# A change to a kernel

A Trainium2 kernel in raw Bass. Each change is traced through the code before it is run; then its result is given, and at the end why.

## The inputs

From the reference program:

~~~python
D_MODEL = 1024
BATCH = 1
SEQ = 256
DEPTH = 2
GRID_W = 64
NA_HEADS = 8
NA_HEAD_DIM = 64
NA_WIDTH = NA_HEADS * NA_HEAD_DIM
NA_ROWS = 8
NA_COLS = 16
Q_BLOCK_COLS = 16
KEY_BAND_COLS = Q_BLOCK_COLS + NA_COLS
N_COL_BLOCKS = GRID_W // Q_BLOCK_COLS
F_GROUPS = 4
F_GROUP_DIM = 128
F_WIDTH = F_GROUPS * F_GROUP_DIM
IN_COLS = 3 * NA_WIDTH + F_WIDTH + 2 * D_MODEL
D_FF = 2816
RMS_EPS = 1e-6
HEAD_DIM = 64
ROT_DIM = HEAD_DIM // 4
ROPE_THETA = 500000.0
NORM_EPS = 1e-6
Q_BLOCK = 128
SB_HEADS = 4
NSA_HEADS = 8
NSA_GROUPS = 2
NSA_HPG = NSA_HEADS // NSA_GROUPS
NSA_CMP_LEN = 32
NSA_CMP_STRIDE = 16
NSA_CMP_HIDDEN = 2 * HEAD_DIM
NSA_SEL_LEN = 64
NSA_SEL_N = 16
NSA_WINDOW = 512
NSA_FORCED_SCORE = 1.0e4
DSA_HEADS = 4
DSA_IDX_HEADS = 8
DSA_IDX_DIM = 32
DSA_IDX_ROT = DSA_IDX_DIM // 4
DSA_TOPK = 256
SB_W = SB_HEADS * HEAD_DIM
NSA_QW = NSA_HEADS * HEAD_DIM
NSA_KVW = NSA_GROUPS * HEAD_DIM
DSA_QW = DSA_HEADS * HEAD_DIM
D_IN = sum(IN_WIDTHS)
def setup_inputs(seed=0):
    out = dict(first_inputs(seed))
    for name, value in second_inputs(seed + 1).items():
        if name != "x":
            out[name + "_2"] = value
    return out
def setup_inputs(seed=0):
    import zlib
    import numpy as np
    out = dict(_drawn_inputs(seed))
    spreads = {}
    factors = {'ffn1_norm_2': 3.031,
     'nsa_q_norm_2': 8.0,
     'nsa_k_norm_2': 8.0,
     'dsa_q_norm_2': 8.0,
     'dsa_k_norm_2': 8.0,
     'ffn2_norm_2': 4.496}
    for name, (base, spread) in spreads.items():
        noise = np.random.default_rng([zlib.crc32(name.encode()), seed]).standard_normal(out[name].shape)
        drawn = base * np.exp(spread * noise) if base else spread * noise
        out[name] = jnp.asarray(drawn.astype(out[name].dtype))
    for name, factor in factors.items():
        out[name] = (out[name] * factor).astype(out[name].dtype)
    return out
~~~

## The kernel

This version passes the check below. Parts that the changes do not touch are left out, as marked.

~~~python
from contextlib import ExitStack
import numpy as np
from concourse import mybir
F32 = mybir.dt.float32
F32R = mybir.dt.float32r
ACT = mybir.ActivationFunctionType
ALU = mybir.AluOpType
AX = mybir.AxisListType
P = 128
D = 1024
KD = D // P
T = 256
TT = T // P
DFF = 2816
# ... lines 15 to 25 left out
GRID_W, NA_ROWS, NA_COLS = 64, 8, 16
# ... lines 27 to 29 left out
SB_HEADS, NSA_HEADS, NSA_GROUPS, DSA_HEADS = 4, 8, 2, 4
IDX_HEADS, IDX_DIM, TOPK = 8, 32, 64
# ... lines 32 to 36 left out
class Stream:
# ... lines 38 to 51 left out
        at = slice(0, 2 * CH) if part == 0 else slice(2 * CH, SLOT)
# ... lines 53 to 67 left out
    def round_hi(self, act, part, base, slot, by=1, behind=2):
# ... lines 69 to 73 left out
    def round_half(self, act, base, slot, c, done, came=None):
# ... lines 75 to 80 left out
        at = slice(c * CH, (c + 1) * CH)
# ... lines 82 to 85 left out
    def rest(self, eng, part, slot, parity):
        eng.wait_ge(self.hi_done[part], slot + 1)
        eng.wait_ge(self.split[part], slot + 2)
        eng.tensor_tensor(
            self.lo[part][:, parity], self.raw[part][:, parity],
            self.hi[part][:, parity].bitcast(F32), ALU.subtract).then_inc(self.split[part], 1)
    def rest_half(self, eng, slot, parity, c, came, count, done):
        eng.wait_ge(came, count)
        eng.wait_ge(self.split[0], slot + 2)
        at = slice(c * CH, (c + 1) * CH)
        eng.tensor_tensor(
            self.lo[0][:, parity, at], self.raw[0][:, parity, at],
            self.hi[0][:, parity, at].bitcast(F32), ALU.subtract).then_inc(done, 1)
    def first_load(self, sp, piece, came):
        at = slice(piece * HALF, (piece + 1) * HALF)
        sp.dma_start(self.raw[0][:, 0, at], self.dram[0][:, at]).then_inc(came, 16)
    def second_load(self, sp, c, came):
        at = slice(c * CH, (c + 1) * CH)
# ... lines 104 to 106 left out
        at = slice(piece * HALF, (piece + 1) * HALF)
        self.nc.scalar.copy(self.hi[0][:, 0, at], self.raw[0][:, 0, at]).then_inc(done, 1)
    def first_lo(self, dve, piece, came, count, done):
        dve.wait_ge(came, count)
        at = slice(piece * HALF, (piece + 1) * HALF)
        dve.tensor_tensor(
            self.lo[0][:, 0, at], self.raw[0][:, 0, at],
            self.hi[0][:, 0, at].bitcast(F32), ALU.subtract).then_inc(done, 1)
# ... lines 115 to 117 left out
    def chunk(self, pe, base, slot, c):
        part = c // 2
        if c != 1:
            pe.wait_ge(self.split[part], base + slot + 3)
        return self.parts(slot, c)
    def parts(self, slot, c):
        part = c // 2
        at = slice((c % 2) * CH, (c % 2) * CH + CH)
# ... lines 126 to 131 left out
    def early_lo(self, dve, base, slot, done):
        dve.wait_ge(self.hi_done[0], base + slot + 1)
        dve.tensor_tensor(
            self.lo[0][:, 1 - slot % 2], self.raw[0][:, slot % 2],
            self.hi[0][:, 1 - slot % 2].bitcast(F32), ALU.subtract).then_inc(done, 1)
    def unsplit(self, pe, base, slot, c):
        part, parity = c // 2, slot % 2
        if c != 1:
            pe.wait_ge(self.loaded[part][parity], 8 * (base + slot - parity) + 16)
        at = slice((c % 2) * CH, (c % 2) * CH + CH)
        return self.raw[part][:, parity, at]
    def taken(self, last, c):
        last.then_inc(self.used[c // 2], 1)
# ... lines 145 to 151 left out
def masked_scores(nc, out, neg_max, scores, bias, scale):
    return nc.vector.tensor_tensor_reduce(out, scores, bias, scale, 3.0e38, ALU.add, ALU.min,
                                          neg_max)
class Marks:
    def __init__(self, sem, prefix, totals, before=None):
# ... lines 157 to 162 left out
    def inc(self, instruction, name):
        self.made[name] += 1
        instruction.then_inc(self.sem[name], 1)
    def need(self, eng, layer, name, k):
        eng.wait_ge(self.sem[name], self.first[name] + layer * self.totals[name] + k)
    def after(self, eng, name):
        eng.wait_ge(self.sem[name], self.first[name] + self.made[name])
# ... lines 170 to 207 left out
    s.py = [ps(f"ps_y{i}", [P, HALF], F32) for i in range(4)]
    s.pa = [ps(f"ps_aux{i}", [P, HALF], F32) for i in range(2)]
# ... lines 210 to 242 left out
    at = (c0 % 2) * T
# ... lines 244 to 251 left out
def root(s, n):
# ... lines 253 to 255 left out
        for j, bias in ((0, s.eps[:, 0:1]), (1, s.eps_square)):
# ... lines 257 to 261 left out
    else:
        nc.scalar.activation(s.rms[:, 0:TT], s.py[0][:, 0:TT], ACT.Sqrt, bias=s.eps[:, 0:1],
                             scale=1.0 / D).then_inc(s.rms_ready, 1)
def first_norm_rows(s, n):
# ... lines 266 to 268 left out
    s.nc.scalar.copy(s.first_rows, s.py[3][:, 0:T]).then_inc(s.rbc_ready, 1)
def joint_gains(s):
# ... lines 271 to 274 left out
    nc.vector.tensor_tensor(s.joint_weights[:, :, 1], s.fgain[:], s.fgain[:],
                            ALU.mult).then_inc(s.joint_ready, 1)
    dve.wait_ge(s.joint_ready, 1)
    nc.vector.tensor_scalar(s.joint_weights[:, :, 1], s.joint_weights[:, :, 1], EPS, None, ALU.add)
    nc.vector.tensor_tensor(s.gains[X2], s.fgain[:], s.par2_all[:, 0, 0:KD],
                            ALU.mult).then_inc(s.joint_ready, 1)
def rescale(s, n, k0, k1):
    dve = s.nc.vector
    dve.wait_ge(s.rbc_ready, spread_count(n) + 1)
    for k in range(k0, k1):
        s.nc.vector.scalar_tensor_tensor(s.x[:, k], s.x[:, k], s.fgain[:, k:k + 1],
                                         s.first_rows, ALU.mult, ALU.mult).then_inc(s.rescaled, 1)
def lead_scalar(s, w, base, slot0, n):
# ... lines 288 to 298 left out
    for k in range(KD):
        act.wait_ge(s.x_ready, NS * n + SUM_OF[k] + 1)
        nc.scalar.activation(s.xh[:, k], s.x[:, k], ACT.Copy,
                             scale=g[:, k:k + 1]).then_inc(s.xh_ready, 1)
        if k % 2 == 1:
            squares(s, n, k // 2)
def first_scalar(s, w):
    nc, act = s.nc, s.nc.scalar
    g = s.gains[0]
    def xh(k):
        act.wait_ge(s.x_came[k // 2], 16)
        nc.scalar.activation(s.xh[:, k], s.x[:, k], ACT.Copy,
                             scale=g[:, k:k + 1]).then_inc(s.xh_ready, 1)
# ... lines 312 to 330 left out
    base, slot, c, factor = came
# ... lines 332 to 339 left out
def enter(s, w, n, came):
# ... lines 341 to 346 left out
    def low(k):
        dve.wait_ge(s.xh_ready, KD * n + k + 1)
        nc.vector.scalar_tensor_tensor(s.xl[:, k], s.x[:, k], g[:, k:k + 1],
                                       s.xh[:, k].bitcast(F32), ALU.mult, ALU.subtract).then_inc(
# ... lines 351 to 362 left out
def first_enter(s, w):
    nc, dve = s.nc, s.nc.vector
    g = s.gains[0]
    def low(k):
        dve.wait_ge(s.xh_ready, k + 1)
        nc.vector.scalar_tensor_tensor(s.xl[:, k], s.x[:, k], g[:, k:k + 1],
                                       s.xh[:, k].bitcast(F32), ALU.mult, ALU.subtract).then_inc(
# ... lines 370 to 403 left out
def inverse(s, n):
    s.nc.vector.wait_ge(s.rms_ready, n + 1)
    width = 2 * TT if n == X2 else TT
    s.nc.vector.reciprocal(s.rcol[:, 0:width], s.rms[:, 0:width]).then_inc(s.rcol_ready, 1)
    s.nc.vector.wait_ge(s.rcol_ready, n + 1)
    s.nc.vector.tensor_copy(s.rcol_hi[:, 0:width], s.rcol[:, 0:width]).then_inc(s.rcol_rounded, 1)
    s.nc.vector.wait_ge(s.rcol_rounded, n + 1)
    s.nc.vector.tensor_tensor(s.rcol_lo[:, 0:width], s.rcol[:, 0:width],
                              s.rcol_hi[:, 0:width].bitcast(F32),
                              ALU.subtract).then_inc(s.rcol_split, 1)
def inverse_rows(s, n):
    s.nc.vector.wait_ge(s.rows_done, spread_count(n))
    s.nc.vector.tensor_copy(s.rbc[:], s.py[1][:, 0:T]).then_inc(s.rbc_ready, 1)
# ... lines 417 to 438 left out
def column_rows(s, bank, first):
    for i in range(TT):
        toks = bank[:, i * P:(i + 1) * P]
        col = slice(first + i, first + i + 1)
        s.nc.tensor.matmul(toks, s.rcol_lo[:, col].to_broadcast([P, P]), s.ident_r[:],
                           start=True, stop=False)
        last = s.nc.tensor.matmul(toks, s.rcol_hi[:, col].to_broadcast([P, P]), s.ident_r[:],
                                  start=False, stop=True)
# ... lines 447 to 464 left out
    last = nc.tensor.matmul(bank[:, 0:T], lo[:, cols], s.xh[:, k], start=False, stop=False)
    if k > 0:
        last = by_hi()
    return last
def both_high(s, bank, part, k, stop=False):
    return s.nc.tensor.matmul(bank[:], part[0][:, k * P:(k + 1) * P],
                              s.xlh[:, k].rearrange("p j t -> p (j t)"), start=k == 0, stop=stop)
def high_low(s, bank, part, k, stop=True):
# ... lines 473 to 483 left out
def ffn_up(s, w, base, slot):
    pe = s.nc.tensor
    gate, bank = w.parts(slot, 0), s.pj[slot % 2]
# ... lines 487 to 492 left out
        last = s.nc.tensor.matmul(bank[:, 0:T], gate[1][:, k * P:(k + 1) * P], s.xh[:, k],
                                  start=False, stop=k == KD - 1)
    w.taken(last, 0)
    up, bank = w.parts(slot, 1), s.pa[slot % 2]
# ... lines 497 to 500 left out
        last = s.nc.tensor.matmul(bank[:, 0:T], up[1][:, k * P:(k + 1) * P], s.xh[:, k],
                                  start=False, stop=k == KD - 1)
# ... lines 503 to 510 left out
        for bank, part in three:
# ... lines 512 to 516 left out
        for bank, part in three:
# ... lines 518 to 522 left out
        for bank, part in three:
# ... lines 524 to 526 left out
        last = high_low(s, s.pj[1], gate1, k)
# ... lines 528 to 556 left out
        last = high_low(s, s.pa[1], up1, k)
# ... lines 558 to 585 left out
    for pair in (4, 6):
# ... lines 587 to 599 left out
        last = low(s.pj[1], gate1, k)
# ... lines 601 to 609 left out
        last = low(s.pa[1], up1, k)
    w.taken(last, 1)
def ffn_down(s, w, base, slot, h_count, stop=False):
# ... lines 613 to 618 left out
        last = product(nc, y_region(s, c, c + 1), (hi[:, cols], lo[:, cols]),
                       (s.hh[:, par], s.hl[:, par]), False, stop and c % 2 == 1)
# ... lines 621 to 643 left out
        last = nc.tensor.matmul(y_region(s, c, c + 1), lo[:, c * P:(c + 1) * P], s.hh[:, par],
                                start=False, stop=False)
# ... lines 646 to 663 left out
        at = s.act[:, slot % 2]
# ... lines 665 to 683 left out
def ffn_vector(s, w, base, slot0, n, f, came):
# ... lines 685 to 691 left out
    def scale_gate(before, k, rows):
        p = k % 2
        dve.wait_ge(s.gate_added, c0 + before + k + 1)
        nc.vector.tensor_tensor(s.act[:, p], s.act[:, p], rows, ALU.mult).then_inc(
# ... lines 696 to 701 left out
    def scale_up(before, k, rows):
        p = k % 2
        dve.wait_ge(s.up_added, c0 + before + k + 1)
        nc.vector.tensor_tensor(s.hid[:, p], s.hid[:, p], rows, ALU.mult).then_inc(s.up_scaled, 1)
    def hidden(before, k):
# ... lines 707 to 709 left out
        nc.vector.tensor_tensor(s.hid[:, p], s.act[:, p], s.hid[:, p],
                                ALU.mult).then_inc(s.hid_done, 1)
# ... lines 712 to 714 left out
        nc.vector.tensor_tensor(s.hl[:, p], s.hid[:, p], s.hh[:, p].bitcast(F32),
                                ALU.subtract).then_inc(s.h_ready, 1)
# ... lines 717 to 778 left out
def normed_vector(s, mark, g, n, between=None):
    nc, dve = s.nc, s.nc.vector
    dve.wait_ge(s.rbc_ready, spread_count(n))
    def scale(p):
# ... lines 783 to 802 left out
def normed_scalar(s, mark, layer, p0=0, p1=KD // 2):
# ... lines 804 to 811 left out
MIX1_TOTALS = dict(
    v_ready=2, u_ready=2, q_hi=4, q_ready=4, k_hi=4, k_ready=4, dft1_done=4, dft1_ready=4, dft2_done=4,
    dft_hi=4, dft_ready=4, gate_ready=16, scores_done=JOBS1, biased=JOBS1,
    exp_ready=2 * JOBS1, inv_sum=JOBS1, probs_ready=JOBS1, probsT_done=JOBS1,
    probsT_ready=JOBS1, pv_done=JOBS1, o_hi=JOBS1, o_ready=JOBS1, sigmoid_ready=16, gated=8,
# ... lines 817 to 832 left out
    m.oh = sb("m1_attn_hi", [P, PAIRS, T], F32R)
    m.ol = sb("m1_attn_lo", [P, PAIRS, T], F32R)
    m.gate = s.over
    m.bias = sb("m1_rel_bias", [P, TT, NA_HEADS, T], F32)
    m.sc = sb("m1_scores", [P, 2, 2, T], F32)
    m.pT = sb("m1_probsT", [P, 2, 4, P], F32)
    m.nmax = sb("m1_neg_max", [P, 2, 2], F32)
    m.sum = sb("m1_exp_sum", [P, 2, 2], F32)
    m.inv = sb("m1_inv_exp_sum", [P, 2, 2], F32)
# ... lines 842 to 844 left out
def project(s, w, base, slot0, q, out, xn=None, between=None):
    nc, pe = s.nc, s.nc.tensor
    slot, c = slot0 + q // 3, q % 3
# ... lines 848 to 854 left out
        part = hi[:, k * P:(k + 1) * P]
# ... lines 856 to 862 left out
        last = nc.tensor.matmul(out, lo[:, k * P:(k + 1) * P], s.nh[:, k], start=False,
                                stop=k == KD - 1)
    w.taken(last, c)
def wide_part(s, w, base, slot0, q0, j, banks, xh, xl, n=None):
# ... lines 867 to 877 left out
def project_wide(s, w, base, slot0, q0, banks, xn=None):
# ... lines 879 to 900 left out
def mix1_tensor(s, m, mark, w, base, slot0, n, layer):
    nc, pe = s.nc, s.nc.tensor
    def need(name, k):
        mark.need(pe, layer, name, k)
# ... lines 905 to 936 left out
    def scores(job):
        pair, i = divmod(job, TT)
        if job >= 1:
            need("biased", job)
        toks = slice(i * P, (i + 1) * P)
        for q, k in ((m.qh, m.kl), (m.ql, m.kh), (m.qh, m.kh)):
            for e in range(2):
                rows = slice(e * DH, (e + 1) * DH)
                last = nc.tensor.matmul(s.py[e][:, 0:T], q[rows, pair, toks], k[rows, pair],
                                        start=k is m.kl, stop=q is m.qh and k is m.kh)
        mark.inc(last, "scores_done")
    def gate(idx):
        if idx >= 2:
            need("gate_ready", idx - 1)
        project(s, w, base, slot0, Q_GATE + idx, s.pj[idx % 2][:, 0:T])
    def turn(job):
        b = job % 2
        need("probs_ready", job + 1)
        if job >= 2:
            need("probsT_ready", job - 1)
        else:
            need("dft_ready", job + 1)
        for e in range(2):
            for kc in range(TT):
                last = nc.tensor.transpose(s.py[2 + b][:, (e * 2 + kc) * P:(e * 2 + kc + 1) * P],
                                           m.sc[:, b, e, kc * P:(kc + 1) * P], s.ident[:])
        mark.inc(last, "probsT_done")
    def values(job):
        pair, b = job // TT, job % 2
        need("probsT_ready", job + 1)
        if job >= 2:
            need("o_ready", job - 1)
        elif job == 0:
            need("dft_ready", 4)
        for e in range(2):
            head = 2 * pair + e
            for kc in range(TT):
                last = nc.tensor.matmul(s.pa[b][e * DH:(e + 1) * DH, 0:P],
                                        m.v[:, kc, head * DH:(head + 1) * DH],
                                        m.pT[:, b, e * 2 + kc], start=kc == 0, stop=kc == TT - 1)
        mark.inc(last, "pv_done")
    def branch(c, j):
        q = Q_Y + c
        hi, lo = w.chunk(pe, base, slot0 + q // 3, q % 3)
        h_, l_ = ((m.oh, m.ol), (m.fh, m.fl))[j]
        for k in range(PAIRS):
            if c == 0 and j == 0:
                need("o_ready", TT * (k + 1))
            cols = slice((j * PAIRS + k) * P, (j * PAIRS + k + 1) * P)
            last = product(nc, s.pj[c % 2][:, j * T:(j + 1) * T], (hi[:, cols], lo[:, cols]),
                           (h_[:, k], l_[:, k]), k == 0, k == PAIRS - 1)
        if j == 0:
            w.taken(last, q % 3)
# ... lines 990 to 992 left out
    for job in range(JOBS1):
# ... lines 994 to 1013 left out
def mix1_scalar(s, m, mark, w, base, slot0, n, layer):
    nc, act = s.nc, s.nc.scalar
    def need(name, k):
        mark.need(act, layer, name, k)
# ... lines 1018 to 1034 left out
    for i in range(TT):
        mark.inc(nc.scalar.activation(m.u[:, i], s.py[2 + i][:], ACT.Copy,
                                      scale=s.rcol[:, i:i + 1]), "u_ready")
# ... lines 1038 to 1047 left out
    def gate(idx):
        q = Q_GATE + idx
        feed(q)
        w.wait_taken(act, base, slot0 + q // 3, q % 3)
        mark.inc(nc.scalar.copy(m.gate[:, idx // 2, idx % 2], s.pj[idx % 2][:, 0:T]), "gate_ready")
    def sigmoid(c):
        for j in range(2):
            need("gate_ready", 2 * c + j + 1)
            col = 3 * KD + j * KD + c
            mark.inc(nc.scalar.activation(m.gate[:, c, j], m.gate[:, c, j], ACT.Sigmoid,
                                          bias=s.par1_all[:, layer, col:col + 1]),
                     "sigmoid_ready")
    def exponent(job):
        need("biased", job + 1)
        b = job % 2
        for e in range(2):
            mark.inc(nc.scalar.activation(m.sc[:, b, e], m.sc[:, b, e], ACT.Exp, scale=-1.0,
                                          bias=m.nmax[:, b, e:e + 1],
                                          accum_out=m.sum[:, b, e:e + 1]), "exp_ready")
    for job in range(JOBS1 + 1):
# ... lines 1068 to 1093 left out
def mix1_vector(s, m, mark, w, base, slot0, n, layer):
    nc, dve = s.nc, s.nc.vector
    def need(name, k):
        mark.need(dve, layer, name, k)
# ... lines 1098 to 1134 left out
    for job in range(JOBS1 + 2):
        b = job % 2
        if job < JOBS1:
            pair, i = divmod(job, TT)
# ... lines 1139 to 1156 left out
        if job >= 2:
# ... lines 1158 to 1160 left out
            oh, ol = m.oh[:, (job - 2) // TT, toks], m.ol[:, (job - 2) // TT, toks]
            mark.inc(nc.vector.tensor_copy(oh, s.pa[b][:, 0:P]), "o_hi")
# ... lines 1163 to 1167 left out
    def gated(c):
# ... lines 1169 to 1187 left out
        for part, slot in MERGE1_LOWS.get(c, ()):
# ... lines 1189 to 1197 left out
GATES = 3 * KD
P2_SBQ, P2_WIDE, P2_CMP, P2_REST, P2_G0, P2_Y = 0, 4, 20, 24, 26, 50
P2_GATE = list(range(P2_G0, P2_Y))
# ... lines 1201 to 1204 left out
NG = NSA_HEADS + DSA_HEADS + 2 * NSA_GROUPS + 1
NORM_W = NG * DH
ZN_DV, ZN_NVW = NORM_W, NORM_W + DH
ZN_W = ZN_NVW + NSA_GROUPS * DH
ZI_IK, ZI_IW, ZI_GATE, ZI_NVS, ZI_DK = 256, 288, 296, 320, 448
NQ_W, ROT = NSA_HEADS * DH, DH // 4
KD_AT = (NSA_HEADS + DSA_HEADS) * DH
NKV = 2 * NSA_GROUPS + 1
SBW = T + P
REPLACED = -3.0e38
NSA_JOBS = [(p, i, br) for p in range(NSA_HEADS // 2) for i in range(TT) for br in (1, 2)]
DSA_JOBS = [(p, i, 3) for p in range(DSA_HEADS // 2) for i in range(TT)]
JOBS = NSA_JOBS + DSA_JOBS
GROUPS = [(p, i) for p in range((NSA_HEADS + DSA_HEADS) // 2) for i in range(TT)]
# ... lines 1219 to 1242 stand in the diff
    xg_done=1, xb_ready=1, gate_ready=24, hid_ready=2,
    part_ready=1, sum_done=1, silu_exp=1, cmp2_done=1, kc_raw=1, square_ready=4, ms_ready=2, root_ready=2, vec_step=64,
    iq_turned=1, iqd_ready=1, k_turned=1, q_turned=1, k_ready=1, kc_dup=1, iqT_done=1, ikT_done=1,
    iqT_ready=1, ikT_ready=1, qT_done=3, qT_ready=3, kT_done=3, kT_ready=3, kcT_done=1,
    kcT_ready=1, vbd_ready=1, gate_exp=1, gate_sig=1, idx_done=2, relu_ready=8, acc_ready=16,
    dbias_ready=2, cs_done=1, cs_ready=1, cexp_ready=1, cp_ready=1, pcT_done=1, pcT_ready=1,
    scores_done=20, biased=20, exp_ready=40, inv_sum=20,
    probs_ready=20, probsT_done=20, probsT_ready=20, pv_done=20, o_hi=12, o_ready=12,
    sigmoid_ready=KD + 1, gated=16, summed=16, m_hi=8, m_ready=8, xn_raw=4, xn_hi=4, xn_ready=4)
PAR2 = NORM_W + DH + 2 * DH + 2 * (CMP_LEN // 2)
def mix2_state(sb, s):
# ... lines 1254 to 1261 left out
    oh = sb("m2_attn_hi", [P, 8, T], F32R)
    ol = sb("m2_attn_lo", [P, 8, T], F32R)
# ... lines 1264 to 1270 left out
    m.oh = oh
    m.ol = ol
# ... lines 1273 to 1287 left out
    m.gate = ([s.squares[:].rearrange("p i d -> p (i d)")[:, g * T:] for g in range(8)]
             + [s.over[:].rearrange("p k j t -> p (k j t)")[:, g * T:] for g in range(16)])
    m.part = s.act[:, 0]
# ... lines 1291 to 1299 left out
    m.turn = [m.qT[:, j] for j in range(4)]
# ... lines 1301 to 1303 left out
    m.scs = (sc[:, 0], sc[:, 1], zv[:, 0])
    m.dbias = s.act
    m.m8 = sb("m2_top8", [P, 8], F32)
    m.iws = sb("m2_index_w", [P, TT, IDX_HEADS], F32)
    m.gsig = sb("m2_branch_gates", [P, TT, 3 * NSA_HEADS], F32)
    m.cs = sk[:, 1].rearrange("p (i h c) -> p i h c", i=TT, c=CB)
    m.cmx = sb("m2_cmp_max", [P, 2, TT * NSA_HEADS], F32)
    m.nmax = sb("m2_neg_max", [P, 2, 2], F32)
    m.sum = sb("m2_exp_sum", [P, 2, 2], F32)
    m.inv = sb("m2_inv_exp_sum", [P, 2, 2], F32)
# ... lines 1314 to 1316 left out
    m.causal = sb("m2_causal", [P, TT, T], F32)
# ... lines 1318 to 1325 left out
def mix2_tensor(s, m, mark, w, base, slot0, n, layer):
    nc, pe = s.nc, s.nc.tensor
    def need(name, k):
        mark.need(pe, layer, name, k)
    def gate(g, between=None):
        if g < 2:
            need("dm_ready", 3 + g)
        else:
            need("gate_ready", g - 1)
        if g == 0:
            need("ikT_ready", 1)
        project(s, w, base, slot0, P2_GATE[g], s.pj[g % 2][:, 0:T], between=between)
# ... lines 1338 to 1351 left out
        sp, bank = m.sw[:, h % 2], s.pj[h % 2]
# ... lines 1353 to 1388 left out
        last = raw_part(k0, k, s.pa[0])
# ... lines 1390 to 1402 left out
    for a in range(2):
        for g in range(NSA_GROUPS):
            at = T + (a * NSA_GROUPS + g) * DH
            for i in range(TT):
                for e in range(2):
                    col = (a * NSA_GROUPS + g) * P + i * DH
# ... lines 1409 to 1421 left out
        slot, c = slot0 + q // 3, q % 3
# ... lines 1423 to 1446 left out
        last = nc.tensor.transpose(s.pj[0][:, i * P:(i + 1) * P],
                                   m.ikdup[:, i].rearrange("p e d -> p (e d)"), s.ident[:])
# ... lines 1449 to 1457 left out
    width = ZN_W - NORM_W
# ... lines 1459 to 1477 left out
    def index(i):
        kw = (i + 1) * P
# ... lines 1480 to 1507 left out
    def turn_queries():
        need("q_turned", 1)
        for c3, bank in enumerate((3, 0, 1)):
# ... lines 1511 to 1514 left out
            for cc in range(2):
                c = 2 * c3 + cc
                for i in range(TT):
                    last = nc.tensor.transpose(s.py[bank][:, cc * T + i * P:cc * T + (i + 1) * P],
                                               m.zn[:, i, c * P:(c + 1) * P], s.ident[:])
            mark.inc(last, "qT_done")
    gate(3, turn_queries)
# ... lines 1522 to 1525 left out
    for i in range(TT):
        for p in range(NSA_HEADS // 2):
            last = nc.tensor.matmul(s.pa[0][:, i * P + p * 2 * CB:i * P + (p + 1) * 2 * CB],
                                    m.qT[:, p, i * P:(i + 1) * P],
                                    m.kcbd[:, p // 2].rearrange("p e c -> p (e c)"))
    mark.inc(last, "cs_done")
    need("kT_ready", 3)
    need("qT_ready", 3)
# ... lines 1534 to 1549 stand in the diff
            last = nc.tensor.transpose(s.pa[0][:, i * P:(i + 1) * P],
                                       m.cs[:, i].rearrange("p h c -> p (h c)"), s.ident[:])
        mark.inc(last, "pcT_done")
    def values(job0):
        pair = job0 // 2
        if pair == 0:
            need("cs_ready", 1)
            need("pcT_ready", 1)
        else:
            need("o_ready", pair)
        for job in (job0, job0 + 1):
            p, i, br = JOBS[job]
            out = out_bank(s, job0)[:, (job % 2 if br == 3 else 0) * P:][:, 0:P]
            if br == 1:
                nc.tensor.matmul(out, m.vbd[:, 2 * p:2 * p + 2].rearrange("p h d -> p (h d)"),
                                 m.pcT[:, i * P:(i + 1) * P], start=True, stop=False)
            need("probsT_ready", job + 1)
            for e in range(2):
                for kc in range(i + 1):
                    v = {1: m.zi[:, kc, ZI_NVS + p // 2 * DH:][:, 0:DH],
                         2: m.zn[:, kc, ZN_NVW + p // 2 * DH:][:, 0:DH],
                         3: m.zn[:, kc, ZN_DV:ZN_DV + DH]}[br]
                    last = nc.tensor.matmul(out[e * DH:(e + 1) * DH], v,
                                            m.pT[:, job % 2, e * (i + 1) + kc],
                                            start=br == 3 and kc == 0, stop=kc == i and br != 1)
            mark.inc(last, "pv_done")
    def scores(job):
        p, i, br = JOBS[job]
        if job >= 2:
            need("biased", job - 1)
        kv = {1: p // 2, 2: NSA_GROUPS + p // 2, 3: NKV - 1}[br]
        qc = p + (NSA_HEADS // 2 if br == 3 else 0)
        for e in range(2):
            rows = slice(e * DH, (e + 1) * DH)
# ... lines 1584 to 1612 stand in the diff
                   else s.pa[c % 2][:, 0:T])
# ... lines 1614 to 1620 stand in the diff
    fed = [6]
    def need(name, k):
        mark.need(act, layer, name, k)
    def chunk(q, wait=True):
        while fed[0] <= q:
            part, slot = (1, fed[0] // 3 + 1) if fed[0] % 3 == 0 else (0, fed[0] // 3 + 2)
            if fed[0] % 3 == 2 and slot == REST_SLOT:
                w.early_hi(act, base, slot0 + slot)
            elif fed[0] % 3 != 1 and (part, slot) not in UNSPLIT:
                w.round_hi(act, part, base, slot0 + slot, 1 + UNSPLIT_AFTER.get((part, slot), 0),
                           1 if (part, slot) == (0, REST_SLOT + 1) else 2)
            fed[0] += 1
        if wait:
            w.wait_taken(act, base, slot0 + q // 3, q % 3)
    def gate_out(g):
        q = P2_GATE[g]
        w.wait_taken(act, base, slot0 + q // 3, q % 3)
        mark.inc(nc.scalar.copy(m.gate[g][:, 0:T], s.pj[g % 2][:, 0:T]), "gate_ready")
    def gate(g):
        chunk(P2_GATE[g], False)
        gate_out(g)
    def wide(b, dests):
# ... lines 1643 to 1646 left out
        for i in range(TT):
            bank = s.py[2 * (b % 2) + i]
            if b == 0:
                mark.inc(nc.scalar.activation(dests[i], bank[:], ACT.Copy,
                                              scale=s.rcol[:, i:i + 1]), "wide_ready")
# ... lines 1652 to 1734 left out
    for c3, bank in enumerate((3, 0, 1)):
        if c3 == 2:
            w.wait_taken(act, base, slot0 + P2_GATE[3] // 3, P2_GATE[3] % 3)
            mark.inc(nc.scalar.copy(m.gate[3][:, 0:T], s.pj[1][:, 0:T]), "gate_ready")
        need("qT_done", c3 + 1)
        mark.inc(nc.scalar.copy(m.qT[:, 2 * c3:2 * c3 + 2].rearrange("p a t -> p (a t)"),
                                s.py[bank][:]), "qT_ready")
    chunk(P2_GATE[3], False)
    need("cs_ready", 1)
    mark.inc(nc.scalar.activation(m.cs[:], m.cs[:], ACT.Exp), "cexp_ready")
    def sigmoids(c):
        need("gate_ready", 3 * c + 3)
        for g, width in ((3 * c, 3),) if c != 2 else ((6, 2), (8, 1)):
            at = m.gate[g][:, 0:width * T]
            mark.inc(nc.scalar.activation(at, at, ACT.Sigmoid), "sigmoid_ready")
    def turned(job):
        if job >= 2:
            need("pv_done", job - 1)
# ... lines 1753 to 1779 stand in the diff
    for c in range(KD):
        need("summed", 2 * c + 2)
        mark.inc(nc.scalar.copy(s.nh[:, c], m.m[c]), "m_hi")
        if c + 2 < KD:
            sigmoids(c + 2)
        if c in MERGE2_CASTS:
# ... lines 1786 to 1788 left out
def mix2_vector(s, m, mark, w, base, slot0, n, layer):
    nc, dve = s.nc, s.nc.vector
    def need(name, k):
        mark.need(dve, layer, name, k)
    def step(ins):
        mark.inc(ins, "vec_step")
        mark.after(dve, "vec_step")
    def after(name):
        mark.after(dve, name)
# ... lines 1798 to 1813 left out
    for j, slot, c in ((1, 1, 0), (0, 0, 2)):
# ... lines 1815 to 1852 left out
    def turn(x, half, cos, sin, name, bufs):
        shape = list(x.shape[:-1]) + [half]
        x1, x2 = x[..., 0:half], x[..., half:2 * half]
        size = 1
        for dim in shape[1:]:
            size *= dim
        t = []
        for buf in bufs:
            flat = buf[:, 0:size]
            t.append(flat.rearrange("p (i g f) -> p i g f", i=shape[1], f=half) if len(shape) == 4
                     else flat)
        for out, a, table in ((t[0], x1, cos), (t[1], x2, sin), (t[2], x2, cos), (t[3], x1, sin)):
            last = nc.vector.tensor_tensor(out, a, table.to_broadcast(shape), ALU.mult)
        step(last)
        nc.vector.tensor_tensor(x1, t[0], t[1], ALU.subtract)
        mark.inc(nc.vector.tensor_tensor(x2, t[2], t[3], ALU.add), name)
# ... lines 1869 to 1873 left out
        shape = [P, TT, h1 - h0, width]
# ... lines 1875 to 1892 left out
    for at, g in ((KD_AT, gq), (keys, gdq), (last_key, gq)):
        n_heads = 4 if at == KD_AT else 1
        k = m.par[:, at:at + n_heads * DH].rearrange("p (g f) -> p g f", f=DH)[:, :, ROT:DH]
        last = nc.vector.tensor_tensor(
            k, k, g.rearrange("p (g f) -> p g f", g=1)[:, :, ROT:DH].to_broadcast(
                [P, n_heads, DH - ROT]), ALU.mult)
# ... lines 1899 to 1952 left out
    def accumulate(i, h):
        kw = (i + 1) * P
# ... lines 1955 to 1957 left out
        at = cq * kw + (0 if i else e % 2 * T)
# ... lines 1959 to 1985 left out
    qscale = m.stat[:, 1].rearrange("p (i g) -> p i g", i=TT)
# ... lines 1987 to 2001 left out
        last = nc.vector.tensor_copy(m.kcbd[rows, :, e],
                                     s.pa[1][rows, 0:2 * CB].rearrange("p (g c) -> p g c", c=CB))
# ... lines 2004 to 2006 left out
    def sort_round(i, r):
        kw = (i + 1) * P
        acc, work, causal = m.acc[:, i, 0:kw], m.work[:, i, 0:kw], m.causal[:, i, 0:kw]
# ... lines 2010 to 2029 left out
    step(nc.vector.tensor_tensor(
        m.cs[:], m.cmask[:].rearrange("p i (h c) -> p i h c", h=1).to_broadcast(
            [P, TT, NSA_HEADS, CB]), m.cs[:], ALU.subtract))
    def over_keys(x):
        return x.rearrange("p (n c) -> p n c", c=1).to_broadcast([P, TT * NSA_HEADS, CB])
    step(nc.vector.tensor_reduce(m.cmx[:, 0], cs, AX.X, ALU.max))
    step(nc.vector.tensor_scalar(m.cmx[:, 0], m.cmx[:, 0], 0.1 * MASKED, None, ALU.max))
    mark.inc(nc.vector.tensor_tensor(cs, cs, over_keys(m.cmx[:, 0]), ALU.subtract), "cs_ready")
    def compressed():
        need("cexp_ready", 1)
        step(nc.vector.tensor_reduce(m.cmx[:, 1], cs, AX.X, ALU.add))
        step(nc.vector.tensor_scalar(m.cmx[:, 1], m.cmx[:, 1], 1e-30, None, ALU.max))
        step(nc.vector.reciprocal(m.cmx[:, 1], m.cmx[:, 1]))
        after("gate_sig")
        g0 = m.gsig[:].rearrange("p i (h r) -> p i h r", r=3)[:, :, :, 0]
# ... lines 2045 to 2106 stand in the diff
        need("m_hi", c + 1)
        mark.inc(nc.vector.tensor_tensor(s.nl[:, c], m.m[c], s.nh[:, c].bitcast(F32),
                                         ALU.subtract), "m_ready")
    low(0, 18)
    for c in range(KD):
# ... lines 2112 to 2114 left out
        mark.inc(nc.vector.tensor_tensor(m.gy[:, b].rearrange("p j t -> p (j t)"), m.gate[g][:, 0:2 * T],
                                         s.pj[b][:], ALU.mult), "gated")
        mark.inc(nc.vector.tensor_tensor(m.gz[:, b, 0], m.gate[g + 2][:, 0:T], s.pa[b][:, 0:T],
                                         ALU.mult), "gated")
        need("gated", 2 * c + 1)
# ... lines 2120 to 2125 left out
        for part, slot in MERGE2_LOWS.get(c, ()):
# ... lines 2127 to 2144 left out
def build(nc, a):
    with ExitStack() as ctx:
# ... lines 2147 to 2192 left out
        def _(sp):
# ... lines 2194 to 2203 left out
            for layer in range(LAYERS):
# ... lines 2205 to 2208 left out
                sp.dma_start(m1.bias[:], a["rel_bias"][layer]).then_inc(s.mixer_loaded, 16)
# ... lines 2210 to 2302 left out
def ffn_chunks(w_in, w_out):
    gate, up, down = columns(w_in[:, :DFF]), columns(w_in[:, DFF:]), row_chunks(w_out)
# ... lines 2305 to 2314 left out
def relative_bias(rpb):
# ... lines 2316 to 2318 left out
    inside = (c[None, :] >= start[:, None]) & (c[None, :] < start[:, None] + NA_COLS)
# ... lines 2320 to 2332 left out
def mix2_chunks(w_in, w_gate, w1, br_a, br_b, br_c, w_out):
# ... lines 2334 to 2338 left out
    rest = cat(dv, nvw)
    width = rest.shape[1]
    rest = rest.reshape(2, 4, P, width).transpose(0, 2, 1, 3).reshape(2, P, 4 * width)
# ... lines 2342 to 2353 left out
def rope_table(pos, rot):
    inv = np.float32(500000.0) ** (-np.arange(0, rot, 2, dtype=np.float32) / np.float32(rot))
    ang = pos.astype(np.float32)[:, None] * inv[None, :]
    return np.stack([np.cos(ang), np.sin(ang)], axis=1)
def block2_constants():
# ... lines 2359 to 2366 left out
    return dict(
        causal=tiles(mask(t[None, :] <= t[:, None])),
# ... lines 2369 to 2390 left out
    for n, chunk in enumerate(chunks):
# ... lines 2392 to 2416 left out
~~~

## The check

Each version is built for the chip and then run in the instruction-level simulator with its race detector on. The run must end, and the outputs must be finite and agree with the reference within bounds. A version can fail by a data race, a semaphore race, a deadlock, NaN or inf, wrong values, a read of memory that it has not written, or a refusal by the build. The simulator fills memory that was never written with NaN and refuses most reads of bytes that still belong to an earlier tile.

## Change 1, to the kernel above

~~~diff
--- before.py
+++ after.py
@@ -1219,24 +1219,20 @@
 def job_group(job):
     p, i, br = JOBS[job]
     return (p + (NSA_HEADS // 2 if br == 3 else 0)) * TT + i
-VALUES_AT = {(job | 1) + 2 if job < len(JOBS) - 2 else len(JOBS): job for job in range(0, len(JOBS), 2)}
-LAST_STEP = len(JOBS)
+TWOS = len(JOBS) // 2
 def score_bank(s, job, e):
-    pair = ((s.py[0], s.py[1]), (s.py[3], s.pa[1]))[job % 2]
-    return pair[e][:, 0:(JOBS[job][1] + 1) * P]
+    at = job % 2 * T
+    return s.py[e][:, at:at + (JOBS[job][1] + 1) * P]
 def out_bank(s, job):
     return s.pa[job // (len(JOBS) - 2)]
-GATE_AT = dict(zip(list(range(18)) + [19, 20], range(4, GATES)))
-TURN_LAG = 2
+LOOP_GATE = GATES - len(JOBS)
 MERGE2_CASTS = {0: (1, 18), 1: (0, 19), 3: (1, 19), 4: (0, 20), 5: (1, 20), 6: (0, 21), 7: (1, 21)}
 MERGE2_LOWS = {2: ((1, 18),), 3: ((0, 19),), 6: ((1, 19), (0, 20))}
 MERGED_LOWS = {1: 0, 2: 1, 5: 2, 7: 3}
-PCT_AT = 2
-GATE_SPLIT = len(JOBS) - 2
-SORT_AT = sorted([*range(1, 16), 9])
-BACK_AT = {1: 10, **{step + 2: P2_GATE[g] // 3 + 1 for step, g in GATE_AT.items()
-                     if P2_GATE[g] % 3 == 2}}
-FRONT_AT = {step + 1: slot + 1 for step, slot in BACK_AT.items()}
+SORTS = (1, 2, 2, 2, 3, 2, 2, 2)
+def lows_before(two):
+    last = P2_GATE[LOOP_GATE] + 2 * two + 3
+    return [(q % 3 // 2, q // 3) for q in (last - 1, last) if q % 3 != 1]
 MIX2_TOTALS = dict(
     sk_ready=2, wide_ready=10, z_done=4, zm_ready=4, abs_ready=4, e_ready=4,
     l_ready=4, sp_ready=4, d_done=4, dm_ready=4, w_ready=4, osb_done=2, osb_hi=2, osb_ready=2,
@@ -1534,16 +1530,14 @@
     def turn(job):
         i = JOBS[job][1]
         need("probs_ready", job + 1)
-        if job >= 1:
-            need("probsT_ready", job)
+        if job >= 2:
+            need("probsT_ready", job - 1)
         for e in range(2):
             for kc in range(i + 1):
                 j = e * (i + 1) + kc
-                last = nc.tensor.transpose(s.py[2][:, j * P:(j + 1) * P],
+                last = nc.tensor.transpose(s.py[2 + job % 2][:, j * P:(j + 1) * P],
                                            m.scs[job % 3][:, j * P:(j + 1) * P], s.ident[:])
         mark.inc(last, "probsT_done")
-    def turn_last():
-        turn(len(JOBS) - 1)
     def turn_compressed():
         need("cp_ready", 1)
         for i in range(TT):
@@ -1584,29 +1578,10 @@
             last = nc.tensor.matmul(score_bank(s, job, e), m.qT[rows, qc, i * P:(i + 1) * P],
                                     m.kbd[rows, kv, e, 0:(i + 1) * P])
         mark.inc(last, "scores_done")
-    def turn_before_last():
-        turn(len(JOBS) - 1 - TURN_LAG)
-    inside = {PCT_AT: turn_compressed, GATE_SPLIT: turn_before_last, LAST_STEP: turn_last}
-    for step in range(LAST_STEP + 1):
-        if step % 2 == 0 and step < len(JOBS):
-            scores(step)
-            scores(step + 1)
-        if step >= TURN_LAG and step != len(JOBS) - 1:
-            turn(step - TURN_LAG)
-        if step == GATE_SPLIT:
-            gate(GATE_AT[step + 1], inside[step])
-        elif step in GATE_AT and step != GATE_SPLIT + 1:
-            gate(GATE_AT[step], inside.get(step))
-        if step in VALUES_AT:
-            values(VALUES_AT[step])
-    for c in range(KD):
+    def branch(c, ks):
         q = P2_Y + c
-        if c < 2:
-            need("gate_ready", GATES - 1 + c)
-        else:
-            need("gated", 2 * (c - 1))
         hi, lo = w.chunk(pe, base, slot0 + q // 3, q % 3)
-        for k in range(8):
+        for k in ks:
             if c == 0 and k >= 2:
                 need("o_ready", {6: 11, 7: 12}.get(k, 2 * (k - 1)))
             out = (s.pj[c % 2][:, 0:T] if k < 2 else s.pj[c % 2][:, T:2 * T] if k < 6
@@ -1614,7 +1589,33 @@
             cols = slice(k * P, (k + 1) * P)
             last = product(nc, out, (hi[:, cols], lo[:, cols]), (m.oh[:, k], m.ol[:, k]),
                            k in (0, 2, 6), k in (1, 5, 7))
-        w.taken(last, q % 3)
+        if ks[-1] == 7:
+            w.taken(last, q % 3)
+    for two in range(TWOS):
+        if two >= 2:
+            values(2 * two - 4)
+        scores(2 * two)
+        scores(2 * two + 1)
+        if two >= 1:
+            turn(2 * two - 2)
+            turn(2 * two - 1)
+        if two == 1:
+            turn_compressed()
+        gate(LOOP_GATE + 2 * two)
+        gate(LOOP_GATE + 2 * two + 1)
+    values(2 * TWOS - 4)
+    turn(2 * TWOS - 2)
+    turn(2 * TWOS - 1)
+    need("gate_ready", GATES - 1)
+    branch(0, range(6))
+    values(2 * TWOS - 2)
+    need("gate_ready", GATES)
+    branch(1, range(6))
+    branch(0, (6, 7))
+    branch(1, (6, 7))
+    for c in range(2, KD):
+        need("gated", 2 * (c - 1))
+        branch(c, range(8))
     project_out(s, s.nh, s.nl, w, base, slot0, P2_O, mark, layer)
 def mix2_scalar(s, m, mark, w, base, slot0, n, layer):
     nc, act = s.nc, s.nc.scalar
@@ -1753,27 +1754,26 @@
         b, width = job % 2, 2 * (JOBS[job][1] + 1)
         need("probsT_done", job + 1)
         mark.inc(nc.scalar.copy(m.pT[:, b, 0:width].rearrange("p j q -> p (j q)"),
-                                s.py[2][:, 0:width * P]), "probsT_ready")
-    for step in range(LAST_STEP + TURN_LAG):
-        if step == PCT_AT + 1:
+                                s.py[2 + b][:, 0:width * P]), "probsT_ready")
+    def exponents(job):
+        b, kw = job % 2, (JOBS[job][1] + 1) * P
+        need("biased", job + 1)
+        for e in range(2):
+            at = m.scs[job % 3][:, e * kw:(e + 1) * kw]
+            mark.inc(nc.scalar.activation(at, at, ACT.Exp, scale=-1.0, bias=m.nmax[:, b, e:e + 1],
+                                          accum_out=m.sum[:, b, e:e + 1]), "exp_ready")
+    for two in range(TWOS + 1):
+        if two >= 1:
+            turned(2 * two - 2)
+            turned(2 * two - 1)
+        if two == 1:
             need("pcT_done", 1)
             mark.inc(nc.scalar.copy(m.pcT[:], s.pa[0][:, 0:T]), "pcT_ready")
-        if TURN_LAG <= step <= LAST_STEP:
-            turned(step - TURN_LAG)
-        if step == LAST_STEP:
-            chunk(P2_GATE[GATE_AT[step - 1]], False)
-            turned(len(JOBS) - 1)
-        if step < len(JOBS):
-            b, kw = step % 2, (JOBS[step][1] + 1) * P
-            need("biased", step + 1)
-            for e in range(2):
-                at = m.scs[step % 3][:, e * kw:(e + 1) * kw]
-                mark.inc(nc.scalar.activation(at, at, ACT.Exp, scale=-1.0, bias=m.nmax[:, b, e:e + 1],
-                                              accum_out=m.sum[:, b, e:e + 1]), "exp_ready")
-        if step == len(JOBS) - 1:
-            gate_out(GATE_AT[step])
-        elif step in GATE_AT:
-            gate(GATE_AT[step])
+        if two < TWOS:
+            exponents(2 * two)
+            exponents(2 * two + 1)
+            gate(LOOP_GATE + 2 * two)
+            gate(LOOP_GATE + 2 * two + 1)
     w.round_hi(act, 0, base, slot0 + 18)
     sigmoids(0)
     sigmoids(1)
@@ -2045,62 +2045,64 @@
         mx = m.cmx[:, 1].rearrange("p (i h) -> p i h", i=TT)
         step(nc.vector.tensor_tensor(mx, mx, g0, ALU.mult))
         mark.inc(nc.vector.tensor_tensor(cs, cs, over_keys(m.cmx[:, 1]), ALU.mult), "cp_ready")
-    assert len(SORT_AT) == TT * (TOPK // 8) and SORT_AT[-1] < len(NSA_JOBS)
-    for step_at in range(LAST_STEP + 3):
-        if step_at < len(JOBS):
-            job = step_at
-            p, i, br = JOBS[job]
-            b, kw = job % 2, (i + 1) * P
-            if job == len(NSA_JOBS):
-                after("dbias_ready")
-            need("scores_done", job + 1)
-            if job >= 3:
-                need("probsT_done", job - 2)
-            bias = (m.dbias if br == 3 else m.causal)[:, i, 0:kw]
-            head = 2 * p + (NSA_HEADS if br == 3 else 0)
-            if job == 0:
-                after("acc_ready")
-            for e in range(2):
-                at = slice(e * kw, (e + 1) * kw)
-                last = masked_scores(nc, m.scs[job % 3][:, at], m.nmax[:, b, e:e + 1],
-                                     score_bank(s, job, e), bias, qscale[:, i, head + e:head + e + 1])
-            mark.inc(last, "biased")
-        if 1 <= step_at <= len(JOBS):
-            job = step_at - 1
-            p, i, br = JOBS[job]
-            b, kw = job % 2, (i + 1) * P
-            need("exp_ready", 2 * job + 2)
-            mark.inc(nc.vector.reciprocal(m.inv[:, b], m.sum[:, b]), "inv_sum")
-            after("inv_sum")
-            for e in range(2):
-                at = m.scs[job % 3][:, e * kw:(e + 1) * kw]
-                col = (2 * p + e) * 3 + br
-                last = nc.vector.tensor_scalar(
-                    at, at, m.inv[:, b, e:e + 1], None if br == 3 else m.gsig[:, i, col:col + 1],
-                    ALU.mult, ALU.bypass if br == 3 else ALU.mult)
-            mark.inc(last, "probs_ready")
-        if step_at == LAST_STEP:
-            w.rest(nc.vector, 1, base + slot0 + 17, 1)
-        if step_at - 1 in VALUES_AT:
-            job0 = VALUES_AT[step_at - 1]
-            bank = out_bank(s, job0)
-            need("pv_done", job0 + 2)
-            for g in range(job_group(job0), job_group(job0 + 1) + 1):
-                at = (slice(0, P), 2 + g // TT, slice((g % TT) * P, (g % TT + 1) * P))
-                out = bank[:, (g - job_group(job0)) * P:][:, 0:P]
-                mark.inc(nc.vector.tensor_copy(m.oh[at], out), "o_hi")
-                after("o_hi")
-                mark.inc(nc.vector.tensor_tensor(m.ol[at], out, m.oh[at].bitcast(F32),
-                                                 ALU.subtract), "o_ready")
-        if step_at == 0:
+    def masked_job(job):
+        p, i, br = JOBS[job]
+        b, kw = job % 2, (i + 1) * P
+        need("scores_done", (job | 1) + 1)
+        if job >= 3:
+            need("probsT_done", job - 2)
+        bias = (m.dbias if br == 3 else m.causal)[:, i, 0:kw]
+        head = 2 * p + (NSA_HEADS if br == 3 else 0)
+        for e in range(2):
+            at = slice(e * kw, (e + 1) * kw)
+            last = masked_scores(nc, m.scs[job % 3][:, at], m.nmax[:, b, e:e + 1],
+                                 score_bank(s, job, e), bias, qscale[:, i, head + e:head + e + 1])
+        mark.inc(last, "biased")
+    def probs(job):
+        p, i, br = JOBS[job]
+        b, kw = job % 2, (i + 1) * P
+        need("exp_ready", 2 * job + 2)
+        mark.inc(nc.vector.reciprocal(m.inv[:, b], m.sum[:, b]), "inv_sum")
+        after("inv_sum")
+        for e in range(2):
+            at = m.scs[job % 3][:, e * kw:(e + 1) * kw]
+            col = (2 * p + e) * 3 + br
+            last = nc.vector.tensor_scalar(
+                at, at, m.inv[:, b, e:e + 1], None if br == 3 else m.gsig[:, i, col:col + 1],
+                ALU.mult, ALU.bypass if br == 3 else ALU.mult)
+        mark.inc(last, "probs_ready")
+    def outs(job0):
+        bank = out_bank(s, job0)
+        need("pv_done", job0 + 2)
+        for g in range(job_group(job0), job_group(job0 + 1) + 1):
+            at = (slice(0, P), 2 + g // TT, slice((g % TT) * P, (g % TT + 1) * P))
+            out = bank[:, (g - job_group(job0)) * P:][:, 0:P]
+            mark.inc(nc.vector.tensor_copy(m.oh[at], out), "o_hi")
+            after("o_hi")
+            mark.inc(nc.vector.tensor_tensor(m.ol[at], out, m.oh[at].bitcast(F32),
+                                             ALU.subtract), "o_ready")
+    assert sum(SORTS) == TT * (TOPK // 8) and 2 * len(SORTS) <= len(NSA_JOBS)
+    for two in range(TWOS):
+        if two == 0:
+            after("acc_ready")
+        if 2 * two == len(NSA_JOBS):
+            after("dbias_ready")
+        masked_job(2 * two)
+        masked_job(2 * two + 1)
+        if two >= 2:
+            outs(2 * two - 4)
+        if two == 0:
             compressed()
-        for r, at_step in enumerate(SORT_AT):
-            if at_step == step_at:
+        if two < len(SORTS):
+            for r in range(sum(SORTS[:two]), sum(SORTS[:two + 1])):
                 sort_round(*divmod(r, TOPK // 8))
-        if step_at in BACK_AT:
-            w.rest(nc.vector, 1, base + slot0 + BACK_AT[step_at], BACK_AT[step_at] % 2)
-        if step_at in FRONT_AT:
-            w.rest(nc.vector, 0, base + slot0 + FRONT_AT[step_at], FRONT_AT[step_at] % 2)
+        probs(2 * two)
+        probs(2 * two + 1)
+        for part, slot in lows_before(two):
+            w.rest(nc.vector, part, base + slot0 + slot, slot % 2)
+    outs(2 * TWOS - 4)
+    w.rest(nc.vector, 1, base + slot0 + 17, 1)
+    outs(2 * TWOS - 2)
     def low(part, slot):
         w.rest(nc.vector, part, base + slot0 + slot, slot % 2)
     def merged_low(c):
~~~

### Trace

1. Hunks in order.
 - Constants: `VALUES_AT`, `GATE_AT`, `SORT_AT`, `BACK_AT` and `FRONT_AT` go. `TWOS`, `LOOP_GATE`, `SORTS` and `lows_before` come. `score_bank` moves from py0/py1 and py3/pa1 to halves of py0/py1.
 - TensorE `turn`: py[2] becomes py[2 + job % 2], and the `probsT_ready` wait is relaxed by one.
 - TensorE loop goes by twos. `branch` is split, over pj, pa and `used`.
 - ScalarE: `turned` reads py[2 + b]; `exponents` and the gates go by twos.
 - VectorE: `masked_job`, `probs`, `outs`, sorts and `w.rest` go by twos.

2. Constants. NSA jobs are 4*2*2 = 16, DSA jobs 2*2 = 4, so `JOBS` is 20, `TWOS` 10 and `LOOP_GATE` 24-20 = 4. Gates 4..23 are issued two per trip, q = 30..49. `SORTS` adds to 1+2+2+2+3+2+2+2 = 16 = 2*(64/8), and 2*8 <= 16, so the assert holds. All sorts end at two = 7, and `after("dbias_ready")` stands at two = 8. This closes.

3. Split counts. `lows_before`:
 - two 0: (1,10),(0,11); two 1: (1,11); two 2: (0,12); two 3: (1,12),(0,13); two 4: (1,13)
 - two 5: (0,14); two 6: (1,14),(0,15); two 7: (1,15); two 8: (0,16); two 9: (1,16),(0,17).
 The tail adds (1,17). The old maps gave back slots 10..16 and front slots 11..17, the same set. `rest` waits `split >= slot + 2`, and each part ascends by one, so no gap exists. Gate 6 (q = 32) needs (1,10), made at the end of two 0, before PE's two 1 needs it.

4. Does ScalarE round those slots in time? `fed` = 27 gives (1,10) and 29 gives (0,11), both before the loop, by `chunk(P2_GATE[3], False)` at the latest. `fed` = 30 gives (1,11) at gate 4, used at VectorE two 1. `fed` = 32 gives (0,12) at gate 6 in two 1, used at two 2. Last: (1,16) at 45, gate 19, two 7; (0,17) at 47, gate 21, two 8; (1,17) at 48, gate 22, two 9, before the tail. All in time.

5. Deadlock, two 0 and 1. PE issues scores 0 and 1, then gates 4 and 5, which need `gate_ready` 3 and 4, made before the loop. VectorE masks 0 and 1 on `scores_done` 2; ScalarE gives `exp_ready` 4; VectorE gives `probs_ready` 2. PE two 1: scores 2 and 3 need `biased` 1 and 2; turns 0 and 1 need `probs_ready` 1 and 2; `turn_compressed` needs `cp_ready` from two 0. `masked_job(3)` needs `probsT_done` 1, from turn(0), which follows scores(3) and does not depend on it. No cycle.

6. Middle trip, two 3. `values(2)` needs `o_ready` 1, from `outs(0)` in VectorE's two 2, and `probsT_ready` 3 and 4, from ScalarE's two 2. Those copies need `pv_done` 1 and 2, from `values(0)` at the head of PE's two 2. `masked_job(7)` needs `probsT_done` 5, turn(4) in PE's two 3, whose `probs_ready` 5 comes from two 2. No cycle.

7. Tail. `values(16)` needs `o_ready` 8 and `probsT_ready` 18; `outs(14)` and ScalarE's two 9 supply them. turn(18) needs `probsT_ready` 17, turn(19) needs 18. `branch(0, range(6))` asks at most `o_ready` 8 and `gate_ready` 23. `outs(16)` raises `o_ready` to 10, so `values(18)`, wanting 9, runs; `outs(18)` gives 12. `branch(0, (6, 7))` waits 11 and 12 afterwards. ScalarE's turned(18) and turned(19) need `pv_done` 17 and 18, from `values(16)`. No cycle.

8. Banks in the tail. pj[0] is freed by `gate_ready` 23, pj[1] by 24. pa[0] gets k = 6 after `o_ready` 11, past the `outs(16)` reads. pa[1] gets branch(1) after PE has waited for 12, past `outs(18)`. The pj groups k = 0..1 and 2..5 run one after another, so the bit clear described in the Trainium skill's PSUM page harms no open group. `taken` fires once per chunk, after k = 7, in order q = 50 then 51.

9. Transposes. turn(job) writes py[2 + job % 2] after `probsT_ready >= job - 1`, so the copy of job-2 from that bank is done; the other bank may be read meanwhile. The pre-loop use of py[3] ended at `qT_ready` 1, and PE waits for `qT_ready` 3 before the loop. `m.pT[:, b]` is kept by `pv_done`.

10. SBUF reuse. `scs[job % 3]` is rewritten only after `probsT_done >= job - 2`, i.e. job-3 transposed. `nmax[b]` is rewritten after VectorE's probs of the previous trip waited for its exponents. `sum[b]` for job 2 follows `biased` 3, issued after the reciprocals of jobs 0 and 1 and their `inv_sum` waits. `compressed()` now follows the mask of job 1; the old code had scs[1] and `m.cs` alive together, since `cs` was transposed at step 2, so they are distinct bytes. What `m.work` aliases is left out.

11. Shared score bank, PE ahead of VectorE. Jobs 2t and 2t+1 lie in the same banks. `masked_job` waits `(job | 1) + 1`, so both halves are written before either is read. In the other direction, scores(2t) waits only `biased` 2t-1, while `masked_job(2t-1)` may still read columns T..2T of the same bank. The Trainium skill's PSUM page says different columns of one bank still collide. Is that read ordered otherwise?

12. For t >= 3, `values(2t-4)` precedes scores(2t) and waits `o_ready >= t-2`. That count is made by `outs(2t-6)`, issued in VectorE's trip t-1 after `masked_job(2t-1)`; the PSUM page gives VectorE as strict FIFO. So these trips close. For t = 1 and t = 2 there is no such wait: `values(0)` asks only for `cs_ready`, `pcT_ready` and `probsT_ready`. The bytes are disjoint there, so no value can be spoiled; only an overlap in time in one bank is left.

13. Timing for t = 2: PE's gate 6 needs split (1,10) near the end of VectorE's two 0, then gates 6 and 7 run about 24 matmuls each. VectorE goes straight to masks 2 and 3, four short operations, finished long before scores(4). For t = 1: PE has gates 4 and 5 between scores(1) and scores(2), some 48 matmuls of 256 columns, about 5 us at the skill's cold rate. VectorE has roughly four compressed-score steps and four mask operations, near 2 us. The mask of job 1 should be over. A VectorE backlog from left-out lines could bring them together.

14. Score starts: each score matmul is a group of its own, so clearing the other half's bits leaves its data. Output tiles stay within one 512-column bank: at most 256 + 256. No new operand form is introduced.

15. Weighing. Counts, slots, values and waits all close. The riskiest access is scores(2) in py[0]/py[1] beside the mask of job 1: disjoint bytes, separated by gates 4 and 5, and from t = 3 ordered by the `need("o_ready", pair)` line. The forecast is a pass, with a bank conflict as the main alternative.

Verdict before the run: it passes the check (chance of passing: 70 in 100).

### Result

The version failed with a data race.

~~~text
PsumBankConflict: PSUM bank conflict (core 0): PE WRITE(ps_y0) and the earlier DVE READ(ps_y0) both use PSUM bank 2, partitions 0-31, and nothing orders them: the earlier instruction is DVE instruction #1634 and engine PE is only synchronized with DVE instructions through #1633.
Prior Instruction I-4964 : DVE TENSOR_TENSOR_REDUCE_ADD_MIN wait:S[m1_scores_done]>=18 out=[dt.float32@m2_scores_set+512:[[1024, 128], [1, 128]], dt.float32@m2_neg_max_set+2:[[4, 128], [1, 1]]] in=[dt.float32@ps_y0_set+256:[[512, 128], [1, 128]], dt.float32@m2_causal_set:[[512, 128], [1, 128]], 300000000000000000000000000000000000000, dt.float32@m2_stats_set+34:[[136, 128], [1, 1]]] isa_opcode=174 verify=True op_name=TENSOR_TENSOR_REDUCE_ADD_MIN rd1_en=True subdim=0 shape=CustomDveShape.TTSS imm2=0.0 row=1 perf_max=0 stateful=False 
Current Instruction I-11840 :  PE Matmult wait:S[m1_biased]>=17 out=[dt.float32@ps_y0_set:[[512, 128], [1, 256]]] in=[dt.float32@m2_k_block_set:[[2560, 64], [1, 256]], dt.float32@m2_qT_set+128:[[1536, 64], [1, 128]]] start_tensor_calc=True stop_tensor_calc=True tile_size=(64, 128) tile_position=(0, 0) 
~~~

## Trying a fix

Step 12 found this fault. The PE write waiting for `m1_biased` 17 is scores(2), whose own wait is `biased` 1; the DVE read at `ps_y0` column 256, instruction #1634, is `masked_job(1)`. The PE is synchronized only through #1633, so it must wait for the whole earlier pair.

~~~diff
--- before.py
+++ after.py
@@ -1571,5 +1571,5 @@
         p, i, br = JOBS[job]
         if job >= 2:
-            need("biased", job - 1)
+            need("biased", job - job % 2)
         kv = {1: p // 2, 2: NSA_GROUPS + p // 2, 3: NKV - 1}[br]
         qc = p + (NSA_HEADS // 2 if br == 3 else 0)
~~~

Each even scores job 2t now waits for `biased` 2t, so both masks of the earlier pair have left `s.py[0]` and `s.py[1]`. The last of them, `masked_job(2t-1)`, needs `probsT_done` 2t-3, made by turn(2t-4) in the PE's previous trip, so no cycle arises. The odd job keeps its count and can follow its partner. The remaining risk is a second fault in the regrouped loops or in what `m.work` aliases. Chance of passing: 85 in 100.

The patched version passed the check.

The run confirms that one changed wait orders the masks before the next scores; the patched version was not run on a chip. It cures the fault and gives up only the overlap of scores(2t) with `masked_job(2t-1)` for t = 1 and 2, since step 12's `o_ready` wait orders later trips. The forecast's "Each even scores job" is false for job 0, which has no wait; `masked_job(1)` has no `probsT_done` wait (`if job >= 3:`).

## Why change 1 failed

Before the change, even jobs used py0/py1 and odd jobs py3/pa1, so `need("biased", job - 1)` covered the last reader of the banks being rewritten.

The deciding rule is the one on the Trainium skill's PSUM page: a TensorE write and a VectorE read in one bank and quadrant at the same time collide even at disjoint columns, raising an error and mostly returning wrong data. A chip would be harmed whenever the two overlap; not run.

The trace in hindsight. Step 11 named the right pair and rule, and step 12 correctly found trips 1 and 2 unordered. Step 12's "no value can be spoiled" was false, though: by the PSUM page a colliding reader mostly gets wrong data. Step 13 then closed it by time: "The mask of job 1 should be over." The check asks for a semaphore order, so durations could not close it.

The timing argument also fails on its own terms. If VectorE lags, PE stops at `need("biased", job - 1)` and is released by the mask of job 0, just as job 1's mask comes next. That release point was in the printed lines. Step 13's figure was wrong too: 48 matmuls of 256 columns take about 10 us at the skill's cold rate of N/1.2. About 5 us is the warm rate. Its "VectorE goes straight to masks 2 and 3" is false as well: after the split of (1,10), `lows_before(0)` still has VectorE make the split of (0,11).

Step 15's "waits all close" contradicts step 12. Its claim that the access was "separated by gates 4 and 5" names no wait on job 1's mask. `gate(4)` and `gate(5)` wait for `gate_ready` 3 and 4, which step 5 had placed before the loop.

To carry over. When a change packs two jobs into halves of one PSUM bank, check that the next write by another engine is ordered after the last reader of either half, by its own wait or by an earlier wait on the same engine, as `o_ready` does from t = 3. Never close a missing order with an estimate of durations.
